# A change to a kernel

A Trainium2 kernel in raw Bass. Each change is traced through the code before it is run; then its result is given, and at the end why.

## The inputs

From the reference program:

~~~python
D_MODEL = 1024
BATCH = 1
SEQ = 1024
DEPTH = 1
DEC_BATCH = 1
DEC_SEQ = 512
PAST_LEN = 128
N_ATT_HEADS = 4
ATT_QK_DIM = 64
ATT_V_DIM = 2 * ATT_QK_DIM
ATT_QK_WIDTH = N_ATT_HEADS * 2 * ATT_QK_DIM
ATT_WIDTH = N_ATT_HEADS * ATT_V_DIM
Q_BLOCK = 128
REL_BUCKETS = 32
REL_MAX_DIST = 128
SSM_D_INNER = D_MODEL
SSM_HEAD_DIM = 64
SSM_HEADS = SSM_D_INNER // SSM_HEAD_DIM
SSM_GROUPS = 2
SSM_HEADS_PER_GROUP = SSM_HEADS // SSM_GROUPS
SSM_STATE = 64
SSM_CONV = 3
SSM_CHUNK = 128
CONV_CH = SSM_D_INNER + 2 * SSM_GROUPS * SSM_STATE
IN_WIDTH = 2 * ATT_QK_WIDTH + ATT_WIDTH + SSM_D_INNER + CONV_CH + 2 * SSM_HEADS
N_EXPERTS = 16
CAPACITY_FACTOR = 2
EXPERT_FF = D_MODEL
PLE_DIM = 256
EPS = 1e-6
kernel_name = 'hybrid_diffattn_ssd_ec_encoder'
~~~

The reference program's inputs, by name, type and shape:

~~~text
x_prompt: float32 [1, 1024, 1024]
x_sample: float32 [1, 512, 1024]
p_prompt: float32 [1, 1, 1024, 256]
p_sample: float32 [1, 1, 512, 256]
rel_bias: float32 [32, 8]
g_mix: float32 [1, 1024]
w_in: float32 [1, 1024, 3872]
conv_w: float32 [1, 3, 1280]
conv_b: float32 [1, 1280]
dt_bias: float32 [1, 2, 16]
a_log: float32 [1, 2, 16]
d_skip: float32 [1, 16]
g_ssm_norm: float32 [1, 1024]
lam_params: float32 [1, 4, 64]
g_subln: float32 [1, 128]
w_att_up: float32 [1, 512, 1024]
w_ssm_up: float32 [1, 1024, 1024]
w_gate: float32 [1, 1024, 2048]
b_gate: float32 [1, 2048]
w_out: float32 [1, 1024, 1024]
g_ffn: float32 [1, 1024]
w_router: float32 [1, 1024, 16]
w_exp_gate: float32 [1, 16, 1024, 1024]
w_exp_up: float32 [1, 16, 1024, 1024]
w_exp_down: float32 [1, 16, 1024, 1024]
w_ple_gate: float32 [1, 1024, 1024]
b_ple_gate: float32 [1, 1024]
w_ple_proj: float32 [1, 256, 1024]
g_final: float32 [1024]
~~~

## The kernel

This version passes the check below. Parts that the changes do not touch are left out, as marked.

~~~python
import math
from contextlib import ExitStack
import concourse.bass as bass
from concourse import mybir
from concourse.alu_op_type import AluOpType as ALU
F32 = mybir.dt.float32
F32R = mybir.dt.float32r
U32 = mybir.dt.uint32
ACT = mybir.ActivationFunctionType
X = mybir.AxisListType.X
P = 128
D = 1024
KT = D // P
T1, T2 = 1024, 512
T = T1 + T2
TT = T // P
TT1 = T1 // P
BLK = 512
NB = T // BLK
# ... lines 20 to 23 left out
NE, CF = 16, 2
C1, C2 = CF * T1 // NE, CF * T2 // NE
C = C1 + C2
PLE = 256
# ... lines 28 to 32 left out
DONE_WITH = []
class Chain:
    def __init__(self, eng, sem, base=0):
        self.eng, self.sem, self.base, self.n = eng, sem, base, 0
    def mark(self, ins):
        self.n += 1
        ins.then_inc(self.sem, 1)
    def wait(self):
        self.eng.wait_ge(self.sem, self.base + self.n)
    def step(self, ins):
        self.mark(ins)
        self.wait()
# ... lines 45 to 48 left out
    def sem(name):
        used.append(nc.alloc_semaphore(prefix + name))
        return used[-1]
# ... lines 52 to 57 left out
    return ctx.enter_context(nc.Block(no_gpsimd_drain=True))
# ... lines 59 to 63 left out
    half = BUCKETS // 2
# ... lines 65 to 78 left out
        sb = lambda n, s, d=F32: ctx.enter_context(nc.sbuf_tensor("nu_" + n, s, d))
        sem = stage_semaphores(nc, ctx, "nu_")
        gain, idn, eps = sb("gain", [P, W]), sb("idn", [P, P]), sb("eps", [P, 1])
        xt, xn = sb("xt", [P, RING, W]), sb("xn", [P, 2, W])
        ssq, var, root, rstd, fix = (sb(n, [P, 2]) for n in ("ssq", "var", "root", "rstd", "fix"))
        tab = sb("tab", [BUCKETS, MAPS])
        hot = w_raw[0:BUCKETS, 1].rearrange("p k c -> p (k c)")
        ps = ctx.enter_context(nc.psum_tensor("nu_ps", [P, 2, K, P], F32))
        ps_line = ctx.enter_context(nc.psum_tensor("nu_ps_line", [MAPS, LINE // BLK, BLK], F32))
        consts_in, set_up, x_in = sem("consts_in"), sem("set_up"), [sem("x_in%d" % r) for r in range(RING)]
        squared, rooted, newton, normed, turned = (sem(n) for n in ("squared", "rooted", "newton", "normed", "turned"))
# ... lines 90 to 158 left out
            def turn(n):
                s = n % 2
                pe.wait_ge(normed, n + 1)
                if n >= 2:
                    pe.wait_ge(lo_done, n - 1)
                for k in range(K):
                    last = pe.transpose(ps[:, s, k], xn[:, s, k * P:(k + 1) * P], idn[:])
                last.then_inc(turned, 1)
# ... lines 167 to 197 left out
        sb = lambda n, s, d=F32: ctx.enter_context(nc.sbuf_tensor(n, s, d))
        sem = stage_semaphores(nc, ctx, "pj_")
# ... lines 200 to 206 left out
        unit_staged, stored, kept = sem("unit_staged"), [sem("stored0"), sem("stored1")], sem("kept")
# ... lines 208 to 354 left out
        sb = lambda n, s, d=F32: ctx.enter_context(nc.sbuf_tensor("cv_" + n, s, d))
        sem = stage_semaphores(nc, ctx, "cv_")
        idn = sb("idn", [P, P])
        raw, mix, gated, nat = sb("raw", [P, 2, T]), sb("mix", [P, 2, T]), sb("gated", [P, 2, T]), sb("nat", [P, 2, TT, P])
        taps = sb("taps", [P, 2, 4])
        tri, ones = sb("tri", [P, 4, P]), sb("ones", [P, P])
# ... lines 361 to 365 left out
        idn_in, landed, step = sem("idn_in"), [sem("landed0"), sem("landed1")], sem("step")
        mixed, silu_done, turned, copied = sem("mixed"), sem("silu_done"), sem("turned"), sem("copied")
        nat_out, t_out = [sem("nat_out0"), sem("nat_out1")], sem("t_out")
        w_landed, w_hi_done, w_split = [sem("w_landed0"), sem("w_landed1")], sem("w_hi_done"), sem("w_split")
        consts_in, prep, prep_exp, sums_done, be_made = sem("consts_in"), sem("prep"), sem("prep_exp"), sem("sums_done"), sem("be_made")
# ... lines 371 to 575 left out
def finish_gates(nc, u_hi, u_lo, w_gate, gate_tiles, w_raw, w_hi, w_lo, gst, g_out, g_d, qkT_d, line_d, lam_params, raw, q_hi, q_lo, k_hi, k_lo, bias0, lam):
    BW = 2 * T1 - P
# ... lines 578 to 585 left out
        sb = lambda n, s, d=F32: ctx.enter_context(nc.sbuf_tensor("fg_" + n, s, d))
        sem = stage_semaphores(nc, ctx, "fg_")
# ... lines 588 to 673 left out
def attend(nc, qkT_d, v_d, line_d, ident, raw, q_hi, q_lo, k_hi, k_lo, bias0, lam, o_ssq, o_d, g_out):
    BW = 2 * T1 - P
# ... lines 676 to 683 left out
    GROUP = 4
    with ExitStack() as ctx:
        sb = lambda n, s, d=F32: ctx.enter_context(nc.sbuf_tensor("at_" + n, s, d))
        sem = stage_semaphores(nc, ctx, "at_")
        idn = sb("idn", [P, P])
        v = sb("v", [P, 2, TT, P])
        bias = (bias0, sb("bias1", [P, 2, BW]))
        squares = sb("squares", [P, GROUP, P])
        S = sb("S", [P, 2, 2, T1])
# ... lines 693 to 698 left out
        ps_t = ctx.enter_context(nc.psum_tensor("at_ps_t", [P, T1], F32))
        ps_o = ctx.enter_context(nc.psum_tensor("at_ps_o", [P, 2, BLK], F32))
        consts_in = sem("consts_in")
        landed, v_landed, bias_landed, o_stored = sem("landed"), [sem("v_landed0"), sem("v_landed1")], [sem("bias0"), sem("bias1")], [sem("o_stored0"), sem("o_stored1")]
        hi_split, q_negated, lo_split = sem("hi_split"), sem("q_negated"), sem("lo_split")
        sc_full, least, exped = sem("sc_full"), sem("least"), sem("exped")
        inverted, weighed, mixed = sem("inverted"), sem("weighed"), sem("mixed")
        turned, aT_done = sem("turned"), sem("aT_done")
# ... lines 707 to 861 left out
def scan_ssm(nc, xb_d, bcT_d, wgt, etot, zgT_d, d_skip, tri_d, ident, decay_d, yT_d, y_kept, var):
    NC, H, HQ, HG = TT, SH, 4, SH // SG
    QUADS = H // HQ
    XR = 4
# ... lines 866 to 868 left out
    BOTH = 2 * H + 4
# ... lines 870 to 873 left out
    with ExitStack() as ctx:
        sb = lambda n, s, d=F32: ctx.enter_context(nc.sbuf_tensor("sc_" + n, s, d))
        sem = stage_semaphores(nc, ctx, "sc_")
        tri, ones, idn, idr = sb("tri", [P, 4, P]), sb("ones", [P, P]), sb("idn", [P, P]), sb("idr", [P, P], F32R)
# ... lines 878 to 880 left out
        wide = sb("wide", [P, 2, H, P])
        prev, step_ = sb("prev", [P, NC, D]), sb("step_", [P, D])
        bT, C2 = sb("bT", [SN, 2, SG, P]), sb("C2", [P, 2, SG, P])
# ... lines 884 to 891 left out
        consts_in, ones_set, far_made, idr_made = sem("consts_in"), sem("ones_set"), sem("far_made"), sem("idr_made")
        picked, laid, bst_in, skip_made, sel_in = sem("picked"), sem("laid"), sem("bst_in"), sem("skip_made"), sem("sel_in")
        x_landed = [sem("x_landed%d" % r) for r in range(XR)]
        spread, st_full, kept, carry_step = sem("spread"), sem("st_full"), sem("kept"), sem("carry_step")
        bc_in, mv_in, z_in = ([sem(n + "0"), sem(n + "1")] for n in ("bc_in", "mv_in", "z_in"))
        cb_full, cb_copied, scaled = sem("cb_full"), sem("cb_copied"), sem("scaled")
        seg_full, exped, added, m_ready, y_full = sem("seg_full"), sem("exped"), sem("added"), sem("m_ready"), sem("y_full")
# ... lines 899 to 903 left out
        S_STATE, S_EA, S_CB, S_Y = 4, 4, 5, 6
        heads = lambda t: t.rearrange("p (h e) -> p h e", e=SP_)
        flat = lambda t: t.rearrange("p h i -> p (h i)")
        y_of = lambda n: y[:, n % 2] if n < STORED else y_kept[:, :, chunk_at(n) * P:(chunk_at(n) + 1) * P]
        side = lambda d: slice(d * SN, (d + 1) * SN)
# ... lines 909 to 1223 left out
def merge_branches(nc, g_d, o_rows, o_ssq, g_subln, ident, yT_d, rate, g_ssm_norm, w_att_up, w_ssm_up, b_gate, m_hi_d, m_lo_d, o_hi, o_lo, y_hi, y_lo, y_raw, w_out, out_done):
    KO = VW // P
    KW = KO + KT
# ... lines 1227 to 1233 left out
    with ExitStack() as ctx:
        sb = lambda n, s, d=F32: ctx.enter_context(nc.sbuf_tensor("mg_" + n, s, d))
        sem = stage_semaphores(nc, ctx, "mg_")
        w_raw = sb("w_raw", [P, 2, KW, P])
        w_hi, w_lo = sb("w_hi", [P, 2, KW, P], F32R), sb("w_lo", [P, 2, KW, P], F32R)
# ... lines 1239 to 1242 left out
        idn, o_gain, xn = sb("idn", [P, P]), sb("o_gain", [P, 1]), sb("xn", [P, VW])
# ... lines 1244 to 1250 left out
        ps_t = ctx.enter_context(nc.psum_tensor("mg_ps_t", [P, 2, KO, P], F32))
        o_landed = [sem("o_landed%d" % b) for b in range(NB)]
        idn_in, o_step, o_rooted = sem("idn_in"), sem("o_step"), sem("o_rooted")
        o_normed, o_turned, o_hi_done, o_lo_done = (sem(n) for n in ("o_normed", "o_turned", "o_hi_done", "o_lo_done"))
        y_landed, consts_in, y_hi_done, y_lo_done = sem("y_landed"), sem("consts_in"), sem("y_hi_done"), sem("y_lo_done")
        logged, rooted, newton = sem("logged"), sem("rooted"), sem("newton")
# ... lines 1257 to 1454 left out
        def _(pe):
# ... lines 1456 to 1462 left out
            for n, (blk, tile) in enumerate(UNITS):
# ... lines 1464 to 1470 left out
                terms = [(w, v, k) for w, v in ((w_hi, y_hi), (w_hi, y_lo), (w_lo, y_hi)) for k in range(KT)]
# ... lines 1472 to 1479 left out
                if n == 0:
                    pe.wait_ge(idn_in, 32)
                    for t in range(TPB):
                        turn_o(t)
                if tile == 0:
                    pe.wait_ge(o_lo_done, TPB * (blk + 1))
                terms = [(w, v, k) for w, v in ((w_hi, o_hi), (w_lo, o_hi), (w_hi, o_lo)) for k in range(KO)]
# ... lines 1487 to 1494 stand in the diff
        idn, gain, wr = sb("idn", [P, P]), sb("gain", [P, D]), sb("wr", [P, KT, NE])
        mh, ml = ([m_slots[:, 2 * i + s, 0:KT * P].rearrange("p (k t) -> p k t", t=P) for s in range(2)] for i in range(2))
        PARTS = [slice(c * KT // 2, (c + 1) * KT // 2) for c in range(2)]
# ... lines 1498 to 1503 stand in the diff
        consts_in, w_in, set_up, w_hi_done, w_split = sem("consts_in"), [sem("w_in0"), sem("w_in1")], sem("set_up"), sem("w_hi_done"), sem("w_split")
        m_in, x_in, stored = [sem("m_in0"), sem("m_in1")], [sem("x_in0"), sem("x_in1")], [sem("stored0"), sem("stored1")]
# ... lines 1506 to 1511 stand in the diff
            w_view = w_out.rearrange("(k p) (c n) -> c p k n", p=P, n=BLK)
            for s in range(2):
                sp.sem_inc(m_in[s], 32)
            for c, ks in enumerate(PARTS):
                sp.dma_start(w_raw[:, ks], w_view[1, :, ks]).then_inc(w_in[c], 16)
            sp.dma_start(gain[:], g_ffn.to_broadcast([P, D])).then_inc(consts_in, 16)
            sp.dma_start(idn[:], ident).then_inc(consts_in, 16)
            sp.dma_start(wr[:], w_router.rearrange("(k p) e -> p k e", p=P)).then_inc(consts_in, 16)
            for s in range(2):
# ... lines 1521 to 1526 stand in the diff
                    sp.wait_ge(mm_full, 4 * it + (2 * s + 6))
                    sp.dma_start(mh[s].bitcast(F32), m_hi_d[:, :, bass.ds(tok, P)]).then_inc(m_in[s], 16)
                    sp.dma_start(ml[s].bitcast(F32), m_lo_d[:, :, bass.ds(tok, P)]).then_inc(m_in[s], 16)
                    sp.wait_ge(h_ready, 2 * it + (s + 3))
                    sp.dma_start(xt[:, s], x[tile]).then_inc(x_in[s], 16)
        @block.gpsimd
        def _(pool):
            with pool.Fori(0, TT // 2) as it:
                for s in range(2):
# ... lines 1536 to 1540 left out
                    pool.sem_inc(pass_pool, 1)
                    pool.dma_start(u2_d[tile], u2[:, s]).then_inc(stored[s], 16)
                    pool.wait_ge(stored[s], 32 * (it + 1))
                    pool.sem_inc(kept, 1)
        @block.scalar
        def _(act):
            act.preload_act_table(ACT.Sqrt)
            for c, ks in enumerate(PARTS):
# ... lines 1549 to 1563 stand in the diff
            def normalised(it, s, n):
                dve.wait_ge(mm_full, 2 * n + 6)
                dve.wait_ge(x_in[s], 16 * (it + 1))
                dve.wait_ge(kept, n + 1)
                dve.tensor_tensor(h[:, s], ps_h[:, s], xt[:, s], ALU.add).then_inc(h_ready, 1)
                dve.wait_ge(rooted, 2 * n + 2)
                c = Chain(dve, norm_step, 6 * n)
                col = lambda t: t[:, s:s + 1]
                c.mark(dve.tensor_scalar(col(var), col(ssq), 1.0 / D, EPS, ALU.mult, ALU.add))
                c.step(dve.reciprocal(col(rstd), col(root)))
                c.step(dve.tensor_tensor(col(fix), col(rstd), col(rstd), ALU.mult))
                c.step(dve.tensor_tensor(col(fix), col(fix), col(var), ALU.mult))
                c.step(dve.tensor_scalar(col(fix), col(fix), -0.5, 1.5, ALU.mult, ALU.add))
                c.step(dve.tensor_tensor(col(rstd), col(rstd), col(fix), ALU.mult))
                dve.scalar_tensor_tensor(out=u2[:, s], in0=h[:, s], scalar=col(rstd), in1=gain[:], op0=ALU.mult, op1=ALU.mult).then_inc(u2_ready, 1)
            def keep_logits(s, n, tile):
                dve.wait_ge(l_full, n + 3)
                dve.tensor_copy(logits[:, tile, :], ps_l[:, s:s + 1, 0:NE]).then_inc(l_read, 1)
            dve.sem_inc(h_ready, 2)
            for c, ks in enumerate(PARTS):
                dve.wait_ge(w_hi_done, c + 1)
                dve.tensor_tensor(w_lo[:, 0, ks], w_raw[:, ks], w_hi[:, 0, ks].bitcast(F32), ALU.subtract).then_inc(w_split, 1)
# ... lines 1586 to 1599 stand in the diff
            def half(it, s, n, c, opening=False):
                if c == 0:
                    pe.wait_ge(m_in[s], 32 * (it + 1))
                    pe.wait_ge(h_ready, n + 1)
                terms = [(v, w, k) for v, w in ((mh, w_hi), (mh, w_lo), (ml, w_hi)) for k in range(KT)]
                for i, (v, w, k) in enumerate(terms):
                    if opening and i == 0:
                        pe.wait_ge(w_hi_done, len(PARTS))
                    if opening and i == KT:
                        pe.wait_ge(w_split, len(PARTS))
                    last = pe.matmul(ps_h[:, s, c * BLK:(c + 1) * BLK], v[s][:, k], w[:, 1 - c, k], start=i == 0, stop=i == len(terms) - 1)
                return last
            def turn(s, n):
                pe.wait_ge(u2_ready, n + 1)
                pe.wait_ge(uT_done, START + n)
                for k in range(KT):
                    last = pe.transpose(ps_t[:, k], u2[:, s, k * P:(k + 1) * P], idn[:])
                last.then_inc(turned, 1)
            def score(s, n):
                pe.wait_ge(uT_done, START + n + 1)
                pe.wait_ge(l_read, n + 1)
                for k in range(KT):
                    last = pe.matmul(ps_l[:, s, 0:NE], uT[:, s, k], wr[:, k], start=k == 0, stop=k == KT - 1)
                last.then_inc(l_full, 1)
            pe.sem_inc(mm_full, 4)
            pe.sem_inc(l_full, 2)
            pe.sem_inc(l_read, 2)
            half(0, 0, 0, 0).then_inc(mm_full, 1)
            half(0, 1, 1, 0)
            half(0, 0, 0, 1, opening=True).then_inc(mm_full, 1)
            pe.wait_ge(consts_in, 48)
# ... lines 1631 to 1687 stand in the diff
                sp.dma_start(ple_d[t][:, c * BLK:(c + 1) * BLK], e_out[:, n % 4]).then_inc(e_out_done[n % 4], 16)
            for done in e_out_done:
# ... lines 1690 to 1817 stand in the diff
    PAIRS = Q // 2
    UNITS = 3 * Q
    unit_weight = [(w, q) for q in range(Q) for w in (w_exp_gate, w_exp_up)] + [(w_exp_down, q) for q in range(Q)]
    groups = ((0, C1), (1, C2))
    HK = KT // 2
    with ExitStack() as ctx:
        sb = lambda n, s, d=F32: ctx.enter_context(nc.sbuf_tensor("ex_" + n, s, d))
        sem = stage_semaphores(nc, ctx, "ex_")
        idn = sb("idn", [P, P])
        w_raw = sb("w_raw", [P, RAW, KT, WC])
        w_hi, w_lo = sb("w_hi", [P, CUT // 2, KT, 2, WC], F32R), sb("w_lo", [P, CUT // 2, KT, 2, WC], F32R)
# ... lines 1829 to 1832 left out
        beside, total = sb("beside", [P, 2, MG, C]), sb("total", [P, 2, MG, C])
# ... lines 1834 to 1837 left out
        ps_t = ctx.enter_context(nc.psum_tensor("ex_ps_t", [P, HK, 2 * P], F32))
# ... lines 1839 to 1842 left out
        turned, x_hi_done, x_split = sem("turned"), sem("x_hi_done"), sem("x_split")
# ... lines 1844 to 1989 left out
            def turn(n, r):
                pe.wait_ge(gathered, 32 * n + 32)
                pe.wait_ge(x_split, 2 * n + r)
                for k in range(HK):
                    for g in range(2):
                        last = pe.transpose(ps_t[:, k, g * P:(g + 1) * P], xg[:, g, (r * HK + k) * P:(r * HK + k + 1) * P], idn[:])
                last.then_inc(turned, 1)
# ... lines 1997 to 2034 left out
def embed_and_norm(nc, h_d, ple_d, w_hi, w_lo0, w_ple_gate, b_ple_gate, g_final, ident, y_tiles):
    HB = D // BLK
    RING, ROWS = 4, 3
    with ExitStack() as ctx:
        sb = lambda n, s, d=F32: ctx.enter_context(nc.sbuf_tensor("fi_" + n, s, d))
        sem = stage_semaphores(nc, ctx, "fi_")
        idn, bias, gain = sb("idn", [P, P]), sb("bias", [P, D]), sb("gain", [P, D])
        w_raw1, w_lo1 = sb("w_raw1", [P, KT, BLK]), sb("w_lo1", [P, KT, BLK], F32R)
        h, ple = sb("h", [P, RING, D]), sb("ple", [P, RING, D])
        a_hi, a_lo = sb("a_hi", [P, 2, KT, P], F32R), sb("a_lo", [P, 2, KT, P], F32R)
        z, sig, squares, rows = sb("z", [P, 2, D]), sb("sig", [P, 2, D]), sb("squares", [P, BLK]), sb("rows", [P, ROWS, D])
        ssq = sb("ssq", [P, 2, HB])
        var, root, rstd, fix = (sb(n, [P, 2]) for n in ("var", "root", "rstd", "fix"))
        ps_g = ctx.enter_context(nc.psum_tensor("fi_ps_g", [P, 2, HB, BLK], F32))
        ps_t = ctx.enter_context(nc.psum_tensor("fi_ps_t", [P, 2, KT, P], F32))
        idn_in, consts_in, w1_in, w1_split = sem("idn_in"), sem("consts_in"), sem("w1_in"), sem("w1_split")
# ... lines 2051 to 2168 left out
        def _(pe):
            def turn(n):
                pe.wait_ge(h_in[n % RING], 16 * (n // RING + 1))
                if n >= 2:
                    pe.wait_ge(lo_done, n - 1)
                for k in range(KT):
                    last = pe.transpose(ps_t[:, n % 2, k], h[:, n % RING, k * P:(k + 1) * P], idn[:])
                last.then_inc(turned, 1)
            def product(n, c):
# ... lines 2178 to 2183 left out
                terms = [(v, w, k) for v, w in ((a_hi, w_hi), (a_lo, w_hi), (a_hi, (w_lo0, w_lo1)[c])) for k in range(KT)]
                for i, (v, w, k) in enumerate(terms):
                    cols = half(c) if w is w_hi else slice(0, BLK)
                    last = pe.matmul(ps_g[:, n % 2, c], v[:, n % 2, k], w[:, k, cols], start=i == 0, stop=i == len(terms) - 1)
                last.then_inc(full, 1)
            pe.wait_ge(idn_in, 16)
            turn(0)
            for n in range(TT):
                product(n, 0)
# ... lines 2193 to 2199 stand in the diff
    xb, bcT = dram("xb_d", T, XBC), dram("bcT_d", XBC // P, P, T)
    line, o = dram("line_d", 2 * HEADS, REP, LINE), dram("o_d", T, VW)
    yT = dram("yT_d", P, KT, T)
    m_hi, m_lo = dram("m_hi_d", P, KT, T), dram("m_lo_d", P, KT, T)
    h, u2 = dram("h_d", T, D), dram("u2_d", T, D)
    decay = dram("decay_d", 4, TT, 2 * SH, P)
    g = dram("g_d", 2, KT, NB, P, BLK)
    ple = dram("ple_d", T, D)
    g_out = [nc.alloc_semaphore("g_out%d" % i) for i in range(2)]
    o_sums = ExitStack()
    o_ssq = o_sums.enter_context(nc.sbuf_tensor("o_ssq", [P, TT, HEADS], F32, side="right"))
    with nc.sbuf_tensor("wgt", [P, TT, 2 * SH], F32) as wgt, nc.sbuf_tensor("etot", [P, TT, 2 * SH], F32) as etot, ExitStack() as first_head:
        with nc.sbuf_tensor("u_hi", [P, KT, T], F32R) as u_hi_now, nc.sbuf_tensor("u_lo", [P, KT, T], F32R) as u_lo_now:
            gate_tiles = sorted(range(2 * KT), key=lambda c: c % KT >= KT // 2)
            with ExitStack() as gate_weights:
                keep = lambda stack, n, s, d=F32: stack.enter_context(nc.sbuf_tensor(n, s, d))
                gw_raw = keep(gate_weights, "gw_raw", [P, 2, KT, P])
                gw_hi, gw_lo = keep(gate_weights, "gw_hi", [P, 2, KT, P], F32R), keep(gate_weights, "gw_lo", [P, 2, KT, P], F32R)
                with ExitStack() as in_weights:
                    w_raw = keep(in_weights, "w_raw", [P, 2, KT, WIN])
                    w_hi, w_lo = keep(in_weights, "w_hi", [P, 2, KT, WIN], F32R), keep(in_weights, "w_lo", [P, 2, KT, WIN], F32R)
# ... lines 2221 to 2232 left out
        half_raw = o_sums.enter_context(nc.sbuf_tensor("half_raw", [P, KT, BLK], F32, side="right"))
# ... lines 2234 to 2236 left out
    y_tiles = [tiles_of(y_prompt)[i] for i in range(TT1)] + [tiles_of(y_sample)[i] for i in range(TT - TT1)]
    with nc.sbuf_tensor("logits", [P, TT, NE], F32) as logits, nc.sbuf_tensor("index", [P, NE + 1, 2], U32) as index, nc.sbuf_tensor("gate", [P, NE + 1, 2], F32) as gate:
        m_stored = [nc.alloc_semaphore("m_stored%d" % s) for s in range(2)]
        with ExitStack() as held:
            keep = lambda n, s, d: held.enter_context(nc.sbuf_tensor(n, s, d))
# ... lines 2242 to 2252 stand in the diff
    DONE_WITH.clear()
    nc.all_engine_barrier()
def kernel(**inputs):
    import numpy as np
    from concourse import bacc
# ... lines 2258 to 2262 left out
    taps = np.concatenate([layer("conv_w"), layer("conv_b")]).T.reshape(XBC // P, P, 4)
    arrays = {
# ... lines 2265 to 2267 left out
        "g_ssm_norm": layer("g_ssm_norm").reshape(KT, P).T, "lam_params": layer("lam_params")[None], "g_subln": layer("g_subln"),
        "w_att_up": layer("w_att_up"), "w_ssm_up": layer("w_ssm_up"), "w_gate": layer("w_gate"),
        "b_gate": layer("b_gate").reshape(2, D // P, P).transpose(1, 2, 0),
        "w_out": layer("w_out"), "g_ffn": layer("g_ffn"), "w_router": layer("w_router"),
        "w_exp_gate": layer("w_exp_gate"), "w_exp_up": layer("w_exp_up"), "w_exp_down": layer("w_exp_down"),
# ... lines 2273 to 2279 stand in the diff
    args = [nc.dram_tensor("in_" + name, a.shape, mybir.dt.from_np(a.dtype), kind="ExternalInput").ap() for name, a in arrays.items()]
    outs = [nc.dram_tensor(name, (1, n, D), F32, kind="ExternalOutput").ap() for name, n in (("y_prompt", T1), ("y_sample", T2))]
    encoder_layer(nc, *args, *outs)
    r = run_bass_kernel_spmd(nc, [{"in_" + name: a for name, a in arrays.items()}], core_ids=[0])
    return r.results[0]["y_prompt"], r.results[0]["y_sample"]
~~~

## The check

Each version is built for the chip and then run in the instruction-level simulator with its race detector on. The run must end, and the outputs must be finite and agree with the reference within bounds. A version can fail by a data race, a semaphore race, a deadlock, NaN or inf, wrong values, a read of memory that it has not written, or a refusal by the build. The simulator fills memory that was never written with NaN and refuses most reads of bytes that still belong to an earlier tile. The race detector takes semaphore waits and drains, with what follows from them, as order. Queue order serves between TensorE's matmuls and transposes, except in the row-tile case below; on another engine it does not order a compute instruction's write after an earlier compute instruction's read, whatever the distance. It also counts as data races, when nothing orders them, two engines on one PSUM bank and 32-partition quadrant, reads included; two matmuls from different row tiles of one tiling mode into one bank and quadrant; and two Pool instructions in which different Q7 cores both read or both write the same 16 partitions, the cores being counted from each operand's start partition. A wait on an engine's compute instruction covers its earlier compute instructions. Most reads of SBUF or PSUM bytes last written under another tensor's name are refused, padding included.

## Change 1, to the kernel above

~~~diff
--- before.py
+++ after.py
@@ -1487,8 +1487,16 @@
                 for i, (w, v, k) in enumerate(terms):
                     last = pe.matmul(ps[:, n % SLOTS, 0], w[:, s, k], v[:, k, toks], start=i == 0, stop=i == len(terms) - 1)
                 last.then_inc(full, 1)
-def project_out(nc, m_hi_d, m_lo_d, x, w_out, w_raw, m_slots, w_hi, w_lo, g_ffn, w_router, ident, logits, h_d, u2_d, m_stored):
+def take_top(chain, left, top_v, top_i, rounds, rows):
+    FOUND = 3.0
+    dve = chain.eng
+    for r in rounds:
+        chain.step(dve.max(top_v[rows, r], left[rows]))
+        chain.step(dve.max_index(top_i[rows, r], top_v[rows, r], left[rows]))
+        chain.step(dve.match_replace(left[rows], top_v[rows, r], left[rows], -FOUND))
+def project_out(nc, m_hi_d, m_lo_d, x, w_out, w_raw, m_slots, w_hi, w_lo, g_ffn, w_router, ident, logits, h_d, u2_d, m_stored, left, top_v, top_i, pT, w_ple_proj, p_raw, pw_raw, p_in, pw_in):
     HB = D // BLK
+    LOOPED = TT1
     with ExitStack() as ctx:
         sb = lambda n, s, d=F32: ctx.enter_context(nc.sbuf_tensor("ou_" + n, s, d))
         sem = stage_semaphores(nc, ctx, "ou_")
@@ -1498,6 +1506,7 @@
         xt, h, u2, uT = sb("xt", [P, 2, D]), sb("h", [P, 2, D]), sb("u2", [P, 2, D]), sb("uT", [P, 2, KT, P])
         squares, eps = sb("squares", [P, D]), sb("eps", [P, 1])
         ssq, var, root, rstd, fix = (sb(n, [P, 2]) for n in ("ssq", "var", "root", "rstd", "fix"))
+        most, total = sb("most", [P, TT1]), sb("total", [P, TT1])
         ps_h = ctx.enter_context(nc.psum_tensor("ou_ps_h", [P, 2, D], F32))
         ps_t = ctx.enter_context(nc.psum_tensor("ou_ps_t", [P, KT, P], F32))
         ps_l = ctx.enter_context(nc.psum_tensor("ou_ps_l", [P, 2, BLK], F32))
@@ -1506,6 +1515,7 @@
         mm_full, h_ready, rooted, norm_step, u2_ready = (sem(n) for n in ("mm_full", "h_ready", "rooted", "norm_step", "u2_ready"))
         pass_pool, kept = sem("pass_pool"), sem("kept")
         turned, uT_done, l_full, l_read = sem("turned"), sem("uT_done"), sem("l_full"), sem("l_read")
+        soft, exped, aff_turned, ranked, left_set = sem("soft"), sem("exped"), sem("aff_turned"), sem("ranked"), sem("left_set")
         block = open_block(nc, ctx)
         @block.sync
         def _(sp):
@@ -1521,6 +1531,8 @@
                 sp.dma_start(xt[:, s], x[s]).then_inc(x_in[s], 16)
             for done in m_stored:
                 sp.wait_ge(done, 32 * KT * NB // 2)
+            sp.dma_start(p_raw[:], pT).then_inc(p_in, 16)
+            sp.dma_start(pw_raw[:], w_ple_proj.rearrange("(k p) d -> p k d", p=P)).then_inc(pw_in, 16)
             with sp.Fori(0, TT // 2 - 1) as it:
                 for s in range(2):
                     tile, tok = sp.snap(2 * it + (s + 2)), sp.snap((2 * it + (s + 2)) * P)
@@ -1549,15 +1561,24 @@
                 act.wait_ge(w_in[c], 16)
                 act.activation(w_hi[:, 0, ks], w_raw[:, ks], ACT.Copy).then_inc(w_hi_done, 1)
             act.wait_ge(set_up, 1)
-            with act.Fori(0, TT // 2) as it:
+            def tile_work(it, s):
+                act.wait_ge(h_ready, 2 * it + (s + 3))
+                act.activation(squares[:], h[:, s], ACT.Square, accum_out=ssq[:, s:s + 1]).then_inc(rooted, 1)
+                act.wait_ge(rooted, 4 * it + (2 * s + 1))
+                act.activation(root[:, s:s + 1], ssq[:, s:s + 1], ACT.Sqrt, bias=eps[:, 0:1], scale=1.0 / D).then_inc(rooted, 1)
+                act.wait_ge(turned, 2 * it + (s + 1))
+                act.wait_ge(l_full, 2 * it + (s + 1))
+                act.activation(uT[:, s], ps_t[:], ACT.Copy).then_inc(uT_done, 1)
+            with act.Fori(0, LOOPED // 2) as it:
                 for s in range(2):
-                    act.wait_ge(h_ready, 2 * it + (s + 3))
-                    act.activation(squares[:], h[:, s], ACT.Square, accum_out=ssq[:, s:s + 1]).then_inc(rooted, 1)
-                    act.wait_ge(rooted, 4 * it + (2 * s + 1))
-                    act.activation(root[:, s:s + 1], ssq[:, s:s + 1], ACT.Sqrt, bias=eps[:, 0:1], scale=1.0 / D).then_inc(rooted, 1)
-                    act.wait_ge(turned, 2 * it + (s + 1))
-                    act.wait_ge(l_full, 2 * it + (s + 1))
-                    act.activation(uT[:, s], ps_t[:], ACT.Copy).then_inc(uT_done, 1)
+                    tile_work(it, s)
+            tile_work(LOOPED // 2, 0)
+            act.preload_act_table(ACT.Exp)
+            act.wait_ge(soft, 2)
+            act.activation(logits[:, 0:TT1], logits[:, 0:TT1], ACT.Exp).then_inc(exped, 1)
+            act.preload_act_table(ACT.Sqrt)
+            for n in range(LOOPED + 1, TT):
+                tile_work(n // 2, n % 2)
         @block.vector
         def _(dve):
             dve.sem_inc(kept, 2)
@@ -1586,14 +1607,38 @@
             dve.wait_ge(consts_in, 48)
             dve.memset(eps[:], EPS).then_inc(set_up, 1)
             normalised(0, 0, 0)
-            with dve.Fori(0, TT // 2 - 1) as it:
+            for done in m_stored:
+                dve.wait_ge(done, 32 * KT * NB // 2)
+            dve.memset(left[:], -1.0).then_inc(left_set, 1)
+            dve.memset(top_v[:], 0.0).then_inc(left_set, 1)
+            dve.memset(top_i[:], 0).then_inc(left_set, 1)
+            with dve.Fori(0, LOOPED // 2) as it:
                 for t in range(2):
                     n, s = 2 * it + (t + 1), (t + 1) % 2
                     normalised(it + (t + 1) // 2, s, n)
                     keep_logits(1 - s, 2 * it + t, bass.ds(2 * it + t, 1))
-            normalised(TT // 2 - 1, 1, TT - 1)
-            for n in (TT - 2, TT - 1):
-                keep_logits(n % 2, n, slice(n, n + 1))
+            dve.wait_ge(l_read, 2 + LOOPED)
+            c = Chain(dve, soft)
+            aff = logits[:, 0:TT1]
+            over = lambda x: x[:].unsqueeze(2).to_broadcast([P, TT1, NE])
+            c.step(dve.tensor_reduce(most[:], aff, X, ALU.max))
+            c.step(dve.tensor_tensor(aff, aff, over(most), ALU.subtract))
+            dve.wait_ge(exped, 1)
+            c.step(dve.tensor_reduce(total[:], aff, X, ALU.add))
+            c.step(dve.reciprocal(total[:], total[:]))
+            c.step(dve.tensor_tensor(aff, aff, over(total), ALU.mult))
+            rank = Chain(dve, ranked)
+            normalised(LOOPED // 2, 1, LOOPED + 1)
+            keep_logits(LOOPED % 2, LOOPED, slice(LOOPED, LOOPED + 1))
+            dve.wait_ge(aff_turned, 1)
+            dve.wait_ge(left_set, 3)
+            rank.step(dve.tensor_copy(left[0:NE], ps_t[0:NE].rearrange("p k t -> p (k t)")))
+            take_top(rank, left, top_v, top_i, range(0, 2), slice(0, NE))
+            for n in range(LOOPED + 2, TT):
+                normalised(n // 2, n % 2, n)
+                keep_logits((n - 1) % 2, n - 1, slice(n - 1, n))
+                take_top(rank, left, top_v, top_i, range(2 * (n - LOOPED - 1), 2 * (n - LOOPED)), slice(0, NE))
+            keep_logits((TT - 1) % 2, TT - 1, slice(TT - 1, TT))
         @block.tensor
         def _(pe):
             pe.sem_inc(uT_done, START)
@@ -1631,57 +1676,59 @@
             turn(0, 0)
             half(0, 1, 1, 1).then_inc(mm_full, 2)
             score(0, 0)
-            with pe.Fori(0, TT // 2 - 1) as it:
+            def tile_work(it, s, aff_in_turns=False):
+                n = 2 * it + (s + 2)
+                half(it + 1, s, n, 0).then_inc(mm_full, 1)
+                if aff_in_turns:
+                    pe.wait_ge(ranked, 1)
+                turn(1 - s, 2 * it + (s + 1))
+                half(it + 1, s, n, 1).then_inc(mm_full, 1)
+                score(1 - s, 2 * it + (s + 1))
+            with pe.Fori(0, LOOPED // 2 - 1) as it:
                 for s in range(2):
-                    n = 2 * it + (s + 2)
-                    half(it + 1, s, n, 0).then_inc(mm_full, 1)
-                    turn(1 - s, 2 * it + (s + 1))
-                    half(it + 1, s, n, 1).then_inc(mm_full, 1)
-                    score(1 - s, 2 * it + (s + 1))
+                    tile_work(it, s)
+            for n in range(LOOPED, TT):
+                if n == LOOPED + 2:
+                    pe.wait_ge(soft, 5)
+                    for k in range(TT1):
+                        last = pe.transpose(ps_t[0:NE, k], logits[:, k], idn[:])
+                    last.then_inc(aff_turned, 1)
+                tile_work((n - 2) // 2, n % 2, aff_in_turns=n == LOOPED + 2)
             turn(1, TT - 1)
             score(1, TT - 1)
-def choose_tokens(nc, logits, token_ids, slot_numbers, ident, index, gate, pT, w_ple_proj, ple_d, w_ple_gate, wg_hi, wg_lo0):
-    groups = ((0, TT1, C1), (TT1, TT, C2))
+def choose_tokens(nc, logits, left, top_v, top_i, ident, index, gate, p_raw, w_raw, p_in, wp_in, ple_d, w_ple_gate, wg_hi, wg_lo0):
     SIDE = 32
-    FOUND = 3.0
     BOTH = SIDE + NE
+    ROUNDS, BEFORE = C1 // 8, 2 * (TT - TT1 - 1)
+    SHARED = ROUNDS - C2 // 8
     KP, HB = PLE // P, D // BLK
     HALVES = [(t, c) for t in range(TT) for c in range(HB)]
+    WG_PARTS = {8: 0, 10: 1, 12: 2, 14: 3}
     with ExitStack() as ctx:
         sb = lambda n, s, d=F32: ctx.enter_context(nc.sbuf_tensor("ch_" + n, s, d))
         sem = stage_semaphores(nc, ctx, "ch_")
-        idn, ids, slots = sb("idn", [P, P]), sb("ids", [P, TT]), sb("slots", [P, P])
-        top, total = sb("top", [P, TT]), sb("total", [P, TT])
-        value = sb("value", [P, TT, NE, 4], F32R)
-        left, struck, zeros, count = (sb(n, [BOTH, T1]) for n in ("left", "struck", "zeros", "count"))
-        pair = sb("pair", [P, TT1, BOTH])
-        top8, place, hot = sb("top8", [BOTH, 2, 8]), sb("place", [P, TT1, BOTH]), sb("hot", [P, 2, TT1 * C1 + (TT - TT1) * C2], F32R)
-        chosen = sb("chosen", [P, NE + 1, 2, 4])
-        p_raw, w_raw = sb("p_raw", [P, KP, T]), sb("w_raw", [P, KP, D])
+        idn = sb("idn", [P, P])
+        top, total = sb("top", [P, TT - TT1]), sb("total", [P, TT - TT1])
+        pair, place = sb("pair", [P, TT - TT1, BOTH]), sb("place", [BOTH, C1])
         p_hi, p_lo = sb("p_hi", [P, KP, T], F32R), sb("p_lo", [P, KP, T], F32R)
         w_hi, w_lo = sb("w_hi", [P, KP, D], F32R), sb("w_lo", [P, KP, D], F32R)
         e_out = sb("e_out", [P, 4, BLK])
         wg_raw = sb("wg_raw", [P, KT, D])
-        ps_a = ctx.enter_context(nc.psum_tensor("ch_ps_a", [BOTH, T1], F32))
-        ps_p = ctx.enter_context(nc.psum_tensor("ch_ps_p", [P, TT1, BOTH], F32))
-        ps_v = ctx.enter_context(nc.psum_tensor("ch_ps_v", [P, 2, BLK], F32))
+        ps_a = ctx.enter_context(nc.psum_tensor("ch_ps_a", [BOTH, BLK], F32))
+        ps_p = ctx.enter_context(nc.psum_tensor("ch_ps_p", [P, 2, SIDE + BOTH], F32))
         ps_e = ctx.enter_context(nc.psum_tensor("ch_ps_e", [P, 2, BLK], F32))
-        consts_in, step, exped, turned, place_turned = (sem(n) for n in ("consts_in", "step", "exped", "turned", "place_turned"))
-        paired = sem("paired")
-        aff_ready, place_ready = sem("aff_ready"), sem("place_ready")
-        aff_hi, value_ready, pass_act = sem("aff_hi"), sem("value_ready"), sem("pass_act")
-        hot_ready, picked, picked_read = sem("hot_ready"), sem("picked"), sem("picked_read")
-        p_in, wp_in, p_hi_done, wp_hi_done, p_split, wp_split = (sem(n) for n in ("p_in", "wp_in", "p_hi_done", "wp_hi_done", "p_split", "wp_split"))
+        idn_in, step, exped, paired, turned = (sem(n) for n in ("idn_in", "step", "exped", "paired", "turned"))
+        place_ready, place_turned = sem("place_ready"), sem("place_turned")
+        p_hi_done, wp_hi_done, p_split, wp_split = (sem(n) for n in ("p_hi_done", "wp_hi_done", "p_split", "wp_split"))
         wg_in, wg_hi_done, wg_lo_done = sem("wg_in"), sem("wg_hi_done"), sem("wg_lo_done")
         e_full, e_copied, e_out_done = sem("e_full"), sem("e_copied"), [sem("e_out%d" % s) for s in range(4)]
         block = open_block(nc, ctx)
-        wide = lambda t: t[:].unsqueeze(2).to_broadcast([P, TT, NE])
+        aff = logits[:, TT1:TT]
+        over = lambda x: x[:].unsqueeze(2).to_broadcast([P, TT - TT1, NE])
+        span = lambda b: slice(b * BLK, (b + 1) * BLK)
         @block.sync
         def _(sp):
-            for out, src in ((idn[:], ident), (ids[:], token_ids), (slots[:], slot_numbers.to_broadcast([P, P]))):
-                sp.dma_start(out, src).then_inc(consts_in, 16)
-            sp.dma_start(p_raw[:], pT).then_inc(p_in, 16)
-            sp.dma_start(w_raw[:], w_ple_proj.rearrange("(k p) d -> p k d", p=P)).then_inc(wp_in, 16)
+            sp.dma_start(idn[:], ident).then_inc(idn_in, 16)
             sp.dma_start(wg_raw[:], w_ple_gate.rearrange("(k p) d -> p k d", p=P)).then_inc(wg_in, 16)
             for n, (t, c) in enumerate(HALVES):
                 sp.wait_ge(e_copied, n + 1)
@@ -1690,128 +1737,92 @@
                 sp.wait_ge(done, 16 * len(HALVES) // 4)
         @block.gpsimd
         def _(pool):
-            pool.wait_ge(p_hi_done, 1)
-            pool.tensor_tensor(p_lo[:], p_raw[:], p_hi[:].bitcast(F32), ALU.subtract).then_inc(p_split, 1)
             pool.wait_ge(wp_hi_done, 1)
             pool.tensor_tensor(w_lo[:], w_raw[:], w_hi[:].bitcast(F32), ALU.subtract).then_inc(wp_split, 1)
-            pool.wait_ge(wg_hi_done, 1)
-            pool.tensor_tensor(wg_lo0[:], wg_raw[:, :, 0:BLK], wg_hi[:, :, 0:BLK].bitcast(F32), ALU.subtract).then_inc(wg_lo_done, 1)
-            pool.wait_ge(wg_lo_done, 1)
+            for b in range(NB):
+                pool.wait_ge(p_hi_done, b + 1)
+                pool.tensor_tensor(p_lo[:, :, span(b)], p_raw[:, :, span(b)], p_hi[:, :, span(b)].bitcast(F32), ALU.subtract).then_inc(p_split, 1)
+            for i in range(4):
+                ks = slice(2 * i, 2 * i + 2)
+                pool.wait_ge(wg_hi_done, i + 1)
+                pool.tensor_tensor(wg_lo0[:, ks], wg_raw[:, ks, 0:BLK], wg_hi[:, ks, 0:BLK].bitcast(F32), ALU.subtract).then_inc(wg_lo_done, 1)
+            pool.wait_ge(wg_lo_done, 4)
         @block.scalar
         def _(act):
             act.preload_act_table(ACT.Exp)
-            act.wait_ge(step, 2)
-            act.activation(logits[:], logits[:], ACT.Exp).then_inc(exped, 1)
-            act.wait_ge(aff_ready, 1)
-            act.activation(value[:, :, :, 1], logits[:], ACT.Copy).then_inc(aff_hi, 1)
-            act.wait_ge(p_in, 16)
-            act.activation(p_hi[:], p_raw[:], ACT.Copy).then_inc(p_hi_done, 1)
             act.wait_ge(wp_in, 16)
             act.activation(w_hi[:], w_raw[:], ACT.Copy).then_inc(wp_hi_done, 1)
+            act.wait_ge(p_in, 16)
+            act.activation(p_hi[:, :, span(0)], p_raw[:, :, span(0)], ACT.Copy).then_inc(p_hi_done, 1)
+            act.wait_ge(step, 2)
+            act.activation(aff, aff, ACT.Exp).then_inc(exped, 1)
+            for b in range(1, NB):
+                act.activation(p_hi[:, :, span(b)], p_raw[:, :, span(b)], ACT.Copy).then_inc(p_hi_done, 1)
             for n in range(len(HALVES)):
-                if n == 8:
+                if n in WG_PARTS:
+                    ks = slice(2 * WG_PARTS[n], 2 * WG_PARTS[n] + 2)
                     act.wait_ge(wg_in, 16)
-                    act.activation(wg_hi[:], wg_raw[:], ACT.Copy).then_inc(wg_hi_done, 1)
+                    act.activation(wg_hi[:, ks], wg_raw[:, ks], ACT.Copy).then_inc(wg_hi_done, 1)
                 act.wait_ge(e_full, n + 1)
                 if n >= 4:
                     act.wait_ge(e_out_done[n % 4], 16 * (n // 4))
                 act.activation(e_out[:, n % 4], ps_e[:, n % 2], ACT.Copy).then_inc(e_copied, 1)
-            act.wait_ge(value_ready, 1)
-            with act.Fori(0, NE // 2) as it:
-                for s in range(2):
-                    expert = bass.ds(2 * it + s, 1)
-                    act.wait_ge(picked, 2 * it + (s + 3))
-                    act.sem_inc(pass_act, 1)
-                    act.activation(chosen[:, expert, 0, :], ps_v[:, s:s + 1, 0:4], ACT.Copy)
-                    for half in (slice(0, C2), slice(C2, 2 * C2)):
-                        ins = act.activation(chosen[half, expert, 1, :], ps_v[0:C2, s:s + 1, 4:8], ACT.Copy)
-                    ins.then_inc(picked_read, 1)
         @block.vector
         def _(dve):
-            dve.wait_ge(consts_in, 48)
             c = Chain(dve, step)
-            c.step(dve.tensor_reduce(top[:], logits[:], X, ALU.max))
-            c.step(dve.tensor_tensor(logits[:], logits[:], wide(top), ALU.subtract))
+            c.step(dve.tensor_reduce(top[:], aff, X, ALU.max))
+            c.step(dve.tensor_tensor(aff, aff, over(top), ALU.subtract))
+            dve.memset(index[:], 0)
+            c.mark(dve.memset(gate[:], 0.0))
+            c.mark(dve.memset(pair[:], 0.0))
+            take_top(c, left, top_v, top_i, range(BEFORE, BEFORE + 1), slice(0, NE))
             dve.wait_ge(exped, 1)
-            c.step(dve.tensor_reduce(total[:], logits[:], X, ALU.add))
+            c.step(dve.tensor_reduce(total[:], aff, X, ALU.add))
             c.step(dve.reciprocal(total[:], total[:]))
-            dve.tensor_copy(value[:, :, :, 0], wide(ids))
-            dve.tensor_copy(value[:, :, :, 3], wide(ids))
-            dve.memset(chosen[:], 0.0)
-            dve.memset(zeros[:], 0.0)
-            dve.memset(pair[:], -1.0)
-            c.step(dve.tensor_tensor(logits[:], logits[:], wide(total), ALU.mult))
-            dve.sem_inc(aff_ready, 1)
-            dve.tensor_copy(pair[:, :, 0:NE], logits[:, 0:TT1])
-            dve.tensor_copy(pair[:, 0:TT - TT1, SIDE:BOTH], logits[:, TT1:TT]).then_inc(paired, 1)
-            dve.wait_ge(aff_hi, 1)
-            dve.tensor_tensor(value[:, :, :, 2], logits[:], value[:, :, :, 1].bitcast(F32), ALU.subtract).then_inc(value_ready, 1)
+            c.step(dve.tensor_tensor(pair[:, :, SIDE:BOTH], aff, over(total), ALU.mult))
+            dve.sem_inc(paired, 1)
+            take_top(c, left, top_v, top_i, range(BEFORE + 1, SHARED), slice(0, NE))
             dve.wait_ge(turned, 1)
-            c.step(dve.tensor_copy(left[:], ps_a[:]))
-            for r in range(C1 // 8):
-                rows = slice(0, BOTH if r < C2 // 8 else NE)
-                c.step(dve.max(top8[rows, r % 2], left[rows]))
-                c.step(dve.match_replace(left[rows], top8[rows, r % 2], left[rows], -FOUND))
-            c.step(dve.tensor_scalar(struck[:], left[:], -0.5 * (1.0 + FOUND), None, ALU.is_lt))
-            c.step(dve.tensor_tensor_scan(count[:], struck[:], zeros[:], 0.0, ALU.add, ALU.add))
-            c.step(dve.tensor_tensor(count[:], count[:], struck[:], ALU.mult))
-            dve.sem_inc(place_ready, 1)
+            c.step(dve.tensor_copy(left[SIDE:BOTH, 0:T2], ps_a[SIDE:BOTH, :]))
+            take_top(c, left, top_v, top_i, range(SHARED, ROUNDS), slice(0, BOTH))
+            flat = lambda x: x[:].rearrange("p r e -> p (r e)")
+            second = slice(C1 - C2, C1)
+            c.step(dve.tensor_copy(place[:], flat(top_i)))
+            c.step(dve.tensor_scalar(place[SIDE:BOTH, second], place[SIDE:BOTH, second], float(T1), None, ALU.add))
+            dve.tensor_copy(place[SIDE:BOTH, 0:C2], place[SIDE:BOTH, second])
+            dve.tensor_copy(flat(top_v)[SIDE:BOTH, 0:C2], flat(top_v)[SIDE:BOTH, second]).then_inc(place_ready, 1)
             dve.wait_ge(place_turned, 1)
-            c.step(dve.tensor_copy(place[:], ps_p[:]))
-            def one_hot(s, n):
-                dve.wait_ge(picked, n + 1)
-                at = 0
-                for t0, t1, cap in groups:
-                    expert = bass.ds(n + SIDE, 1) if t0 else bass.ds(n, 1)
-                    size = (t1 - t0) * cap
-                    ins = dve.tensor_tensor(hot[:, s, at:at + size].rearrange("p (t c) -> p t c", c=cap), place[:, 0:t1 - t0, expert].to_broadcast([P, t1 - t0, cap]), slots[:, 0:cap].unsqueeze(1).to_broadcast([P, t1 - t0, cap]), ALU.is_equal)
-                    at += size
-                ins.then_inc(hot_ready, 1)
-            dve.sem_inc(picked, 2)
-            dve.sem_inc(picked_read, 2)
-            with dve.Fori(0, NE // 2) as it:
-                for s in range(2):
-                    one_hot(s, 2 * it + s)
-            dve.wait_ge(picked_read, NE + 2)
-            dve.tensor_copy(index[:], chosen[:, :, :, 0])
-            dve.tensor_tensor(gate[:], chosen[:, :, :, 1], chosen[:, :, :, 2], ALU.add)
+            for g, at in ((0, 0), (1, SIDE)):
+                dve.tensor_copy(index[:, 0:NE, g], ps_p[:, 0, at:at + NE])
+                dve.tensor_copy(gate[:, 0:NE, g], ps_p[:, 1, at:at + NE])
         @block.tensor
         def _(pe):
-            pe.wait_ge(consts_in, 48)
-            pe.wait_ge(paired, 1)
-            for t in range(TT1):
-                last = pe.transpose(ps_a[:, t * P:(t + 1) * P], pair[:, t], idn[:])
-            last.then_inc(turned, 1)
+            def turn_second():
+                pe.wait_ge(idn_in, 16)
+                pe.wait_ge(paired, 1)
+                for t in range(TT - TT1):
+                    last = pe.transpose(ps_a[:, t * P:(t + 1) * P], pair[:, t], idn[:])
+                last.then_inc(turned, 1)
             for n, (t, c) in enumerate(HALVES):
                 if n == 0:
                     pe.wait_ge(wp_hi_done, 1)
-                    pe.wait_ge(p_hi_done, 1)
+                if c == 0 and t % (BLK // P) == 0:
+                    pe.wait_ge(p_hi_done, t * P // BLK + 1)
+                if n == 2:
+                    turn_second()
                 if n >= 2:
                     pe.wait_ge(e_copied, n - 1)
-                terms = [(v, w, k) for v, w in ((p_hi, w_hi), (p_lo, w_hi), (p_hi, w_lo)) for k in range(KP)]
+                terms = [(v, w, k) for v, w in ((p_hi, w_hi), (p_hi, w_lo), (p_lo, w_hi)) for k in range(KP)]
                 for i, (v, w, k) in enumerate(terms):
                     if n == 0 and i == KP:
-                        pe.wait_ge(p_split, 1)
-                    if n == 0 and i == 2 * KP:
                         pe.wait_ge(wp_split, 1)
+                    if c == 0 and t % (BLK // P) == 0 and i == 2 * KP:
+                        pe.wait_ge(p_split, t * P // BLK + 1)
                     last = pe.matmul(ps_e[:, n % 2], v[:, k, t * P:(t + 1) * P], w[:, k, c * BLK:(c + 1) * BLK], start=i == 0, stop=i == len(terms) - 1)
                 last.then_inc(e_full, 1)
             pe.wait_ge(place_ready, 1)
-            for t in range(TT1):
-                last = pe.transpose(ps_p[:, t], count[:, t * P:(t + 1) * P], idn[0:BOTH, 0:BOTH])
-            last.then_inc(place_turned, 1)
-            pe.wait_ge(value_ready, 1)
-            with pe.Fori(0, NE // 2) as it:
-                for s in range(2):
-                    expert = bass.ds(2 * it + s, 1)
-                    pe.wait_ge(hot_ready, 2 * it + (s + 1))
-                    pe.wait_ge(picked_read, 2 * it + (s + 1))
-                    at = 0
-                    for g, (t0, t1, cap) in enumerate(groups):
-                        for t in range(t0, t1):
-                            last = pe.matmul(ps_v[0:cap, s, 4 * g:4 * g + 4], hot[:, s, at:at + cap], value[:, t, expert, :].rearrange("p e v -> p (e v)"), start=t == t0, stop=t == t1 - 1)
-                            at += cap
-                    last.then_inc(picked, 1)
+            pe.transpose(ps_p[:, 0, 0:BOTH], place[:], idn[0:BOTH, 0:BOTH])
+            pe.transpose(ps_p[:, 1, 0:BOTH], top_v[:].rearrange("p r e -> p (r e)"), idn[0:BOTH, 0:BOTH]).then_inc(place_turned, 1)
 def run_experts(nc, u2_d, index, gate, w_exp_gate, w_exp_up, w_exp_down, ident, h_d):
     WC, RAW, CUT, AHEAD = 256, 4, 4, 3
     Q, MG = D // WC, WC // P
@@ -2193,7 +2204,7 @@
                 if n + 1 < TT:
                     turn(n + 1)
                 product(n, 1)
-def encoder_layer(nc, x, p, table, g_mix, w_in, taps, dt_bias, a_log, d_skip, g_ssm_norm, lam_params, g_subln, w_att_up, w_ssm_up, w_gate, b_gate, w_out, g_ffn, w_router, w_exp_gate, w_exp_up, w_exp_down, w_ple_gate, b_ple_gate, w_ple_proj, g_final, ident, tri, one_hot, token_ids, slot_numbers, y_prompt, y_sample):
+def encoder_layer(nc, x, p, table, g_mix, w_in, taps, dt_bias, a_log, d_skip, g_ssm_norm, lam_params, g_subln, w_att_up, w_ssm_up, w_gate, b_gate, w_out, g_ffn, w_router, w_exp_gate, w_exp_up, w_exp_down, w_ple_gate, b_ple_gate, w_ple_proj, g_final, ident, tri, one_hot, y_prompt, y_sample):
     dram = lambda name, *shape: nc.dram_tensor(name, shape, F32).ap()
     tiles = lambda d: d.rearrange("(i p) c -> i p c", p=P)
     qkT, v, zgT, xbcT, dt = dram("qkT_d", 2 * QKW, T), dram("v_d", T, VW), dram("zgT_d", P, KT, T), dram("xbcT_d", XBC, T), dram("dt_d", T, 2 * SH)
@@ -2242,11 +2253,16 @@
             turned = keep("o_hi", [P, VW // P, T], F32R), keep("o_lo", [P, VW // P, T], F32R)
             halves = keep("half_hi", [P, 2, KT, BLK], F32R), keep("half_lo", [P, 2, KT, BLK], F32R)
             merge_branches(nc, g, tiles(o), o_ssq, g_subln, ident, yT, rate, g_ssm_norm, w_att_up, w_ssm_up, b_gate, m_hi, m_lo, *turned, *halves, half_raw, w_out, m_stored)
-            project_out(nc, m_hi, m_lo, x, w_out, half_raw, turned[1], *halves, g_ffn, w_router, ident, logits, tiles(h), tiles(u2), m_stored)
-        o_sums.close()
+            kept = lambda n, s, d=F32: o_sums.enter_context(nc.sbuf_tensor(n, s, d, side="right"))
+            left, top_v, top_i = kept("left", [32 + NE, T1]), kept("top_v", [32 + NE, C1 // 8, 8]), kept("top_i", [32 + NE, C1 // 8, 8], U32)
+            p_raw, pw_raw = kept("p_raw", [P, PLE // P, T]), kept("pw_raw", [P, PLE // P, D])
+            p_in, pw_in = nc.alloc_semaphore("p_in"), nc.alloc_semaphore("pw_in")
+            project_out(nc, m_hi, m_lo, x, w_out, half_raw, turned[1], *halves, g_ffn, w_router, ident, logits, tiles(h), tiles(u2), m_stored, left, top_v, top_i, p, w_ple_proj, p_raw, pw_raw, p_in, pw_in)
         DONE_WITH.extend(m_stored + g_out)
         with nc.sbuf_tensor("wg_hi", [P, KT, D], F32R) as wg_hi, nc.sbuf_tensor("wg_lo0", [P, KT, BLK], F32R) as wg_lo0:
-            choose_tokens(nc, logits, token_ids, slot_numbers, ident, index, gate, p, w_ple_proj, tiles(ple), w_ple_gate, wg_hi, wg_lo0)
+            choose_tokens(nc, logits, left, top_v, top_i, ident, index, gate, p_raw, pw_raw, p_in, pw_in, tiles(ple), w_ple_gate, wg_hi, wg_lo0)
+            o_sums.close()
+            DONE_WITH.extend([p_in, pw_in])
             run_experts(nc, u2, index, gate, w_exp_gate, w_exp_up, w_exp_down, ident, h)
             embed_and_norm(nc, tiles(h), tiles(ple), wg_hi, wg_lo0, w_ple_gate, b_ple_gate, g_final, ident, y_tiles)
     nc.clear_and_free_semaphores(DONE_WITH)
@@ -2273,7 +2289,6 @@
         "w_ple_gate": layer("w_ple_gate"), "b_ple_gate": layer("b_ple_gate"), "w_ple_proj": layer("w_ple_proj"),
         "g_final": np.asarray(inputs["g_final"])[None],
         "ident": np.eye(P, dtype=np.float32), "tri": triangles(), "one_hot": bucket_one_hot(),
-        "token_ids": np.arange(T, dtype=np.float32).reshape(TT, P).T, "slot_numbers": np.arange(1, P + 1, dtype=np.float32)[None],
     }
     arrays = {name: np.ascontiguousarray(a) for name, a in arrays.items()}
     nc = bacc.Bacc("TRN2", target_bir_lowering=False, num_devices=1)
~~~

### Trace

**Step 1, the hunks in order.**
- `take_top` is new: `max`, `max_index`, `match_replace`, each stepped on a chain. `project_out` gains `left`, `top_v`, `top_i`, `p_raw`, `pw_raw` and two DMA semaphores.
- New SBUF tensors `most`, `total`; new semaphores `soft`, `exped`, `aff_turned`, `ranked`, `left_set`.
- SP loads `p_raw`, `pw_raw` after `m_stored`.
- ACT loops 4 trips, then tile 8, an `Exp` over tiles 0 to 7, then tiles 9 to 11.
- DVE: three memsets, a 4-trip loop, softmax of tiles 0 to 7, first ranking rounds between tail tiles.
- PE: 3 trips, then tiles 8 to 11 unrolled, with logits transposed into `ps_t[0:NE]`.
- `choose_tokens` drops the one-hot matmuls. It softmaxes tiles 8 to 11, continues ranking, and transposes `place` and `top_v` through `ps_p`.
- PLE splits are cut by block, gate-weight splits by `ks`. `token_ids` and `slot_numbers` go; `o_sums.close()` moves later.

**Step 2, is every tile still covered?** ACT's Fori handles tiles 0 to 7, `tile_work(4, 0)` is 8, the Python loop is 9, 10, 11. DVE's loop normalises 1 to 8 and keeps 0 to 7. The tail normalises 9, keeps 8, normalises 10, keeps 9, normalises 11, keeps 10, then 11. PE's Fori gives n = 2 to 7. For n=9, `tile_work(3, 1)` recomputes 2*3+1+2 = 9; for n=8 it waits `m_in[0]` at 32*5 = 160, its fifth load. All twelve are covered.

**Step 3, can the softmax insertion lock?** DVE waits `l_read` 10: PE's preset 2 plus eight keeps, so no partial set of increments meets it. DVE steps `soft` to 2 and waits `exped`. ACT reaches Exp after tile 8. That needs `h_ready` 11 (2 plus tiles 0 to 8, issued), `turned` 9 and `l_full` 9 (2 plus scores 0 to 6). `turned` 9 comes from PE's `tile_work(3, 1)`, whose `half` asks `h_ready` 10 and whose `turn` asks `u2_ready` 9; both precede the softmax on DVE. Exp therefore runs, and DVE goes on to `soft` 5. Tile 9's `rooted` 20 comes from ACT after Exp, which no longer needs DVE by then.

**Step 4, does the logits transpose race on `ps_t`?** Before it PE ran `score(0, 8)`, which waits `uT_done` START+9, so ACT's read of tile 8's `ps_t` is finished. `pe.wait_ge(soft, 5)` orders the final multiply before the read. Eight [128,16] inputs give [16,128] outputs over 1024 columns, two banks. DVE reads after `aff_turned` 1. PE's next write is `turn(1, 9)`, behind `pe.wait_ge(ranked, 1)`. ACT cannot enter before `turned` 10. DVE needs `l_full` 11 for keep 8, namely scores 0 to 8, already before the transpose. The intervening `half(…10, 0)` needs `h_ready` 11, already reached, and writes only `ps_h`. The handshake closes in both directions.

**Step 5, tail after ranking.** Normalising tile 10 waits `mm_full`; `half(10,1)` follows `turn(9)`, which wants `u2_ready` 10, issued before the aff wait. Keep 9 wants `l_full` 12, from score 9 via ACT tile 9. Score 11 wants `l_read` 12, preset 2 plus keeps 0 to 9. No cycle appears.

**Step 6, memory under the kept tensors.** `left`, `top_v`, `top_i` are wholly memset before use, and `left_set` 3 is waited. They may lie over bytes of the merge stage. Both DVE and SP wait all of `m_stored` (384 each), which covers the DMA reads. Part of the block boundary's own ordering is in left-out lines. Space: `o_hi`/`o_lo` 49152, halves 65536, `half_raw` 16384, kept tensors 25600, small residents about 1.2 KiB, `ou_` about 42 KiB. That is near 196 KiB against about 208 KiB, with the unseen `rate` uncounted.

**Step 7, rounds.** C1=128 gives 16 rounds. Ranking does 0-1, then 2-3 at n=10 and 4-5 at n=11. `BEFORE`=6, `SHARED`=8: then 6, 7, and 8 to 15 jointly. The second group gets 8 rounds, 64 picks. Its `left` columns 512 to 1023 remain -1, below any affinity. Rows 16 to 31 hold -1 and produce finite results. Every instruction is stepped, so same-engine read-after-write, which the Trainium skill's VectorE page says the DRAIN does not protect, is waited.

**Step 8, is the index layout the old one?** `top_i` to fp32 `place` is exact below 1536. Rows 32 to 47, columns 64 to 127 gain 1024, then are copied to columns 0 to 63, matching the old duplicated halves; `top_v` likewise. After transposition `index[:, 0:NE, 0]` reads columns 0 to 15 and group 1 reads 32 to 47. Slot order becomes rank order, but each index keeps its gate in the same slot. The spare expert column is zeroed, as `chosen` was. Would equal affinities inside one eight break this? `max_index` must then give distinct positions; the Trainium skill does not say. That remains a small value risk.

**Step 9, PSUM and quadrants.** `ps_p` spans 640 bytes and both transposes finish before `place_turned`. The former `ps_p` was 1536 bytes and 512-wide bank outputs followed it, so shorter tensors already were padded. DVE reads `ps_a[32:48]` after `turned`, while PE writes `ps_e` in other banks. The single-input copies at partition 32 cover 16 rows and are legal here, and the identity slice is 48 by 48 for K=48.

**Step 10, `choose_tokens` waits.** `step` 2 is reduce and subtract, then ACT Exp. ACT does `w_hi` and `p_hi` block 0 first, so PE halves 0 and 1 need only those and Pool's splits. At n=2 PE waits `paired`, which needs `exped`, not any PE result. Remaining `p_hi` blocks precede ACT's half loop. At t=0, 4, 8 PE waits 1, 2, 3 on both `p_hi_done` and `p_split`. Pool's last `wg_lo_done` 4 matches parts at n=8, 10, 12, 14. `p_raw` reads by Pool follow ACT's `p_in` wait through `p_hi_done`.

**Step 11, signatures and lifetime.** Both calls match their parameters in order. The removed inputs leave dictionary and parameter list together. `o_sums.close()` follows the last reader, and `p_in`, `pw_in` join `DONE_WITH` only after `choose_tokens`.

**Step 12, weighing.** No certain fault was found. The riskiest new access is the reuse of `ps_t` for affinities, closed by `pe.wait_ge(ranked, 1)` and the `uT_done` wait in `score`. Remaining doubts are ties in `max_index` and the partly unseen stage boundary. The forecast is a pass.

Verdict before the run: it passes the check (chance of passing: 80 in 100).

### Result

The version passed the check. It also gave the right result on a Trainium2 chip.

## Why change 1 passed

A near version failed with a data race:

~~~text
RaceCondition: Single-core race (core 0)
WRITE(top_i) without proper synchronization with prior op READ(mg_ml) that updates m_stored1 to 384, but this WRITE only waited on m_stored1 >= 352 since its last clear or decrement (257 increments before that are not counted). The prior op is SDMA packets on SWDGE queue 0 (qPoolDynamic) engines 0,1,2,3,4,5,6,7,8,9,10,11,12,13,14,15 (#111 on engine 0).
Prior Instruction I-10728 :  PL DMACopy out=[dt.float32@m_lo_d_set+11776:[[12288, 128], [1, 512]]] in=[dt.float32@mg_ml_set+512:[[1024, 128], [1, 512]]] queue=qPoolDynamic mode=Copy oob_is_err=True cce_op=AluOpType.bypass single_packet=False ant_dge_precooked=False  update:S[m_stored1]+=16
[cut]
~~~

From that version to this one:

~~~diff
--- before.py
+++ after.py
@@ -1608,4 +1608,6 @@
             dve.memset(eps[:], EPS).then_inc(set_up, 1)
             normalised(0, 0, 0)
+            for done in m_stored:
+                dve.wait_ge(done, 32 * KT * NB // 2)
             dve.memset(left[:], -1.0).then_inc(left_set, 1)
             dve.memset(top_v[:], 0.0).then_inc(left_set, 1)
~~~

The place most easily broken is the first write into newly placed SBUF. `left`, `top_v` and `top_i` are allocated after `merge_branches` ends, so they may lie on bytes that its staging tensors used. Its last stores are DMAs issued from the Pool queue, and they may still be reading those bytes when `project_out` starts.

Here `for done in m_stored: dve.wait_ge(done, 32 * KT * NB // 2)` stands before the three memsets. With KT 8 and NB 3 the count is 384 on each semaphore, so every store into `m_hi_d` and `m_lo_d` has finished reading. SP has its own wait before it fills `p_raw` and `pw_raw`, but that wait does not hold DVE back.

The near version lacks the two DVE lines. Its message names `WRITE(top_i)`, which is the DVE memset, against `READ(mg_ml)` by I-10728, a store into `m_lo_d` that brings `m_stored1` to 384. The write was ordered only after 352, two increments of 16 short. How order up to 352 reached DVE is not printed.

The rule comes from the message, and the DMA page supports it: only the full semaphore count tells that a DMA's data has moved.

The trace in hindsight. The forecast was right. Step 6 decided it: it names the merge stage's bytes, has DVE and SP both wait for 384 (32*8*3/2), and ties this to the DMA reads. Step 12 ranks the `ps_t` reuse as riskiest, though the near run broke at step 6's place.

One detail of step 2 is false: `m_in[0]` at 160 is the preset `sp.sem_inc(m_in[s], 32)`, which stands for tile 0, plus four loads, so tile 8 is SP's fourth load on it and not the fifth. The count itself is right, so the verdict does not change. Rechecked values include `turned` 9, `l_full` 11, `uT_done` START+9, `ranked` 1, 25600 bytes of kept tensors, `BEFORE` 6, `SHARED` 8, and 640 bytes of `ps_p`.

Step 9's padding claim is a guess about the builder; step 6 leaves part of the block boundary and `rate` to unseen lines. The pass settles space and placement for the build, and the boundary order for the race detector. For ties in `max_index` it speaks only for the inputs run.

To carry over. When a change allocates a tensor over space freed by a stage whose stores may still be in flight, check that each engine that first writes it is ordered after the full completion count of those stores. Another engine's wait for that count does not by itself order this one.
